# A change to a kernel

A Trainium2 kernel in Tile. Each change is traced through the code before it is run; then its result is given, and at the end why.

## The inputs

From the reference program:

~~~python
D_MODEL = 1024
BATCH = 1
SEQ = 256
DEPTH = 1
HEAD_DIM = 64
MOBA_HEADS = 8
DSA_HEADS = 8
N_HEADS = MOBA_HEADS + DSA_HEADS
MIX_WIDTH = N_HEADS * HEAD_DIM
MOBA_WIDTH = MOBA_HEADS * HEAD_DIM
DSA_WIDTH = DSA_HEADS * HEAD_DIM
MOBA_BLOCK = 256
MOBA_TOPK = 3
IDX_HEADS = 4
IDX_DIM = 64
DSA_TOPK_MAX = 256
N_BUCKETS = 32
MAX_DISTANCE = 4096
PEER_HEADS = 8
PEER_NKEYS = 128
PEER_EXPERTS = PEER_NKEYS * PEER_NKEYS
PEER_DKEY = 256
PEER_TOPK = 16
Q_CHUNK = 128
T_CHUNK = 128
EPS = 1e-6
PROJ_SIZES = (MOBA_WIDTH, MOBA_WIDTH, MOBA_WIDTH, DSA_WIDTH, DSA_WIDTH, DSA_WIDTH,
              IDX_HEADS * IDX_DIM, IDX_DIM, IDX_HEADS)
PROJ_WIDTH = 3 * MOBA_WIDTH + 3 * DSA_WIDTH + IDX_HEADS * IDX_DIM + IDX_DIM + IDX_HEADS
DEPTH_2 = 2
N_MIXERS = 2
ROPE_THETA = 10000.0
NORM_EPS = 1e-6
Q_BLOCK = 128
NSA_Q_HEADS = D_MODEL // HEAD_DIM
NSA_KV_HEADS = 4
NSA_GROUP = NSA_Q_HEADS // NSA_KV_HEADS
CMP_BLOCK = 32
CMP_STRIDE = 16
CMP_HIDDEN = 4 * HEAD_DIM
SEL_BLOCK = 64
def setup_inputs(seed=0):
    out = dict(first_inputs(seed))
    for name, value in second_inputs(seed + 1).items():
        if name != "x":
            out[name + "_2"] = value
    return out
def setup_inputs(seed=0):
    import zlib
    import numpy as np
    out = dict(_drawn_inputs(seed))
    spreads = {}
    factors = {'norm_attn': 7.068,
     'norm_ffn': 6.368,
     'norm_final': 7.559,
     'nsa_phi_b1_2': 44.17,
     'nsa_phi_b2_2': 41.144,
     'swa_sinks_2': 12.721,
     'ada_b_2': 3.611,
     'norm_g_2': 2.931,
     'nsa_cmp_pe_2': 4.271}
    for name, (base, spread) in spreads.items():
        noise = np.random.default_rng([zlib.crc32(name.encode()), seed]).standard_normal(out[name].shape)
        drawn = base * np.exp(spread * noise) if base else spread * noise
        out[name] = __import__('jax').numpy.asarray(drawn.astype(out[name].dtype))
    for name, factor in factors.items():
        out[name] = (out[name] * factor).astype(out[name].dtype)
    return out
~~~

## The kernel

This version passes the check below. Parts that the changes do not touch are left out, as marked.

~~~python
from collections import deque
import numpy as np
import concourse.bass as bass
from concourse import mybir
from concourse._compat import with_exitstack
F32 = mybir.dt.float32
F32R = mybir.dt.float32r
BF = mybir.dt.bfloat16
I32 = mybir.dt.int32
U32 = mybir.dt.uint32
AF = mybir.ActivationFunctionType
OP = mybir.AluOpType
AX = mybir.AxisListType.X
T, KC = 256, 8
BIG, HUGE, EPS = 1e30, 3e38, 1e-6
NE = 128
# ... lines 17 to 23 left out
_P = [("c", 8), ("c2", 8), ("b_ada", 48), ("b_ada2", 96), ("n_attn", 8), ("n_ffn", 8), ("n_fin", 8),
      ("ng2", 64), ("phi_b1", 4), ("b2k", 1), ("b2v", 64), ("pe", 32), ("sinks", 16), ("relT", 16)]
def _cols(spec):
    at, n = {}, 0
    for name, w in spec:
        at[name] = (n, n + w)
        n += w
    return at, n
# ... lines 32 to 34 left out
NCAND = sum((b - a) * n for a, b, n in PAIRS)
@with_exitstack
def two_blocks_kernel(ctx, tc, cst, prm, x_in, pos_in, ada1, ada2, win_f, win_v, wout1, wq, subk, pu, pv,
                      nin_f, nin_v, phi1, phi2, nout, sin_f, sout, mup, mdown, out, dump=None):
    nc = tc.nc
    PE, ACT, DVE, POOL, SP = nc.tensor, nc.scalar, nc.vector, nc.gpsimd, nc.sync
    perm = ctx.enter_context(tc.tile_pool(name="perm", bufs=1))
    psum = ctx.enter_context(tc.tile_pool(name="psum", bufs=1, space=bass.MemoryType.PSUM))
# ... lines 43 to 45 left out
    x = perm.tile([128, KC, T], F32, name="xres")
    y = perm.tile([128, KC, T], F32, name="ybuf")
    hxi = perm.tile([128, KC, T + 2], F32R, name="hhi")
    hxo = perm.tile([128, KC, T + 2], F32R, name="hlo")
# ... lines 50 to 56 left out
    rows = perm.tile([128, 512], F32, name="rows")
    mods = perm.tile([128, 3, 48], F32, name="mods")
# ... lines 59 to 75 left out
    class Arena:
        def __init__(self, start=0, end=NE * T):
            self.at, self.end = start, end
        def __call__(self, *shape):
            n = int(np.prod(shape))
            n += n % 2
            v = big[:, self.at:self.at + n]
            self.at += n
            assert self.at <= self.end, self.at
            return view(v[:, :int(np.prod(shape))], *shape)
        def many(self, count, *shape):
            return [self(*shape) for _ in range(count)]
# ... lines 88 to 91 left out
    def P(name, lo=0, n=None):
        a, b = PC[name]
        return prmt[:, a + lo:b if n is None else a + lo + n]
    def const(dst, name, rows=128, on=SP):
        a, b = CC[name]
        on.dma_start(dst, cst[0:rows, a:b])
    class Ring:
        def __init__(self, views):
            self.v, self.i = list(views), 0
# ... lines 101 to 103 left out
    def bank(tag):
        return psum.tile([128, 512], F32, name=f"ps_{tag}", tag=tag, bufs=1 if tag in "yz" else 2)
    bg, credit = deque(), [0.0]
    def later(cost, fn):
        bg.append((cost, fn))
    def tick(us):
        credit[0] = min(credit[0] + us, us)
        while bg and credit[0] > 0:
            cost, fn = bg.popleft()
            credit[0] -= cost
            fn()
    def drain(left=0):
        while len(bg) > left:
            bg.popleft()[1]()
    fills = deque()
    def fill(n=1):
        for _ in range(n):
            if fills:
                fills.popleft()()
    def flush():
        while fills:
            fills.popleft()()
    def warm(n):
        b = bank("s")
        for _ in range(n):
# ... lines 129 to 147 left out
    class Stream:
        def __init__(self):
            self.loaded = self.done = self.used = self.freed = 0
        def load(self):
            while self.loaded < min(len(plan), self.done + RAW):
                SP.dma_start(wraw[:, self.loaded % RAW], plan[self.loaded])
                self.loaded += 1
        def pieces(self, n=2):
            assert self.done < min(self.loaded, self.freed + RING)
            w, hi, lo = (v[:, self.done % n] for v, n in ((wraw, RAW), (whi, RING), (wlo, RING)))
            def piece(i):
# ... lines 159 to 163 left out
                if i == n:
                    self.done += 1
                    self.load()
            return [lambda i=i: piece(i) for i in range(n + 1)]
        def split(self, upto, n=1):
            self.load()
            while self.done < min(upto, len(plan)):
                for f in self.pieces(n):
                    f()
        def get(self, ahead=3, held=0):
            self.freed = self.used - held
            self.split(self.used + min(ahead, RING - held))
# ... lines 176 to 178 left out
    def lin(ps, ahead=3, n=T):
        w = []
        def part(q):
            if q == 0:
                w.extend(ws.get(ahead=ahead))
            hi, lo = w
            for k in (2 * q, 2 * q + 1):
                c = slice(k * 128, (k + 1) * 128)
                PE.matmul(ps(), hi[:, c], hxi[:, k, 0:n], start=(k == 0), stop=False)
                PE.matmul(ps(), hi[:, c], hxo[:, k, 0:n], start=False, stop=False)
                PE.matmul(ps(), lo[:, c], hxi[:, k, 0:n], start=False, stop=(k == KC - 1))
        return [lambda q=q: part(q) for q in range(4)]
    def lin_pair_q(done, n=2):
        b = []
        def ps(i):
            if not b:
                b.append(bank("mm"))
            return b[0][:, i * T:(i + 1) * T]
        for i in range(n):
            fills.extend(lin(lambda i=i: ps(i)))
        last = fills.pop()
        fills.append(lambda: (last(), done(b[0])))
    def lin_outer(n=2, ext=False):
        if ext:
            b = [bank("mm") for _ in range(n)]
            out, m = [v[:, 0:T + 2] for v in b], T + 2
        else:
            b, m = bank("mm"), T
            out = [b[:, i * T:(i + 1) * T] for i in range(n)]
        w = []
        def part(k):
            if k == 0:
                w.extend(ws.get(ahead=1 if ext else 3, held=i) for i in range(n))
            for i, (hi, lo) in enumerate(w):
# ... lines 213 to 216 left out
                PE.matmul(o, lo[:, c], hxi[:, k, 0:m], start=False, stop=(k == KC - 1), skip_group_check=True)
        return b, deque((lambda k=k: part(k)) for k in range(KC))
    def lin_pair(n=2, us=1.3, outer=False):
        if outer:
            b, parts = lin_outer(n)
            for f in parts:
# ... lines 223 to 225 left out
        b = bank("mm")
# ... lines 227 to 231 left out
    def lin_tok_q(dst):
        b = []
        def part(g):
            if g == 0:
                b.extend(bank("mm") for _ in range(2))
# ... lines 237 to 241 left out
                    PE.matmul(b[tt], hhi[:, k, s], hi[:, c], start=(k == 0), stop=False)
                    PE.matmul(b[tt], hhi[:, k, s], lo[:, c], start=False, stop=False)
                    PE.matmul(b[tt], hlo[:, k, s], hi[:, c], start=False, stop=(k == 7))
            if g == 3:
                for tt in range(2):
                    ACT.activation(dst[:, tt], b[tt], AF.Copy)
        fills.extend([lambda g=g: part(g) for g in range(4)])
    def lin_tok(dst):
        lin_tok_q(dst)
        while fills:
            fill()
            tick(1.3)
    class Acc:
        def __init__(self):
            self.b = [bank("a"), bank("a"), bank("y"), bank("z")]
        def out(self, d):
            return self.b[d // 2][:, (d % 2) * T:(d % 2 + 1) * T]
        def add(self, ah, al, first, last):
            hi, lo = ws.get()
            for d in range(8):
                c, o = slice(d * 128, (d + 1) * 128), self.out(d)
                PE.matmul(o, hi[:, c], ah, start=first and d % 2 == 0, stop=False, skip_group_check=True)
                PE.matmul(o, hi[:, c], al, start=False, stop=False, skip_group_check=True)
                PE.matmul(o, lo[:, c], ah, start=False, stop=last, skip_group_check=True)
    split_i = [0]
    def split_act(a):
        i = split_i[0] % 2
        split_i[0] += 1
        ACT.activation(ahi[:, i], a, AF.Copy)
        DVE.tensor_tensor(alo[:, i], a, ff(ahi[:, i]), op=OP.subtract)
        return ahi[:, i], alo[:, i]
# ... lines 273 to 289 stand in the diff
            k, w = self.i, self.feed.get()
            for c in range(4):
                PE.matmul(self.ps[32 * c:32 * c + 32], self.cnd[:, k:k + 1].to_broadcast([128, 32]),
                          w[c // 2][:, (c % 2) * 512:(c % 2 + 1) * 512],
                          start=(k == 0), stop=(k == KC - 1), skip_group_check=True)
            self.i += 1
# ... lines 296 to 302 stand in the diff
            DVE.tensor_tensor(self.m, ps[:, 0:16], self.b, op=OP.add)
        def steps(self):
            return [self.step] * KC + [self.evac, self.turn]
    class AdaV(Ada):
        def __init__(self, *args, acc, **kw):
            super().__init__(*args, **kw)
            self.acc = acc
        def step(self):
            k, c = self.i, self.cnd[:, self.i:self.i + 1]
            for half, w in enumerate(self.feed.get()):
                a = self.acc[:, half * 1024:(half + 1) * 1024]
                if k == 0:
                    DVE.tensor_scalar(a, w, c, None, op0=OP.mult)
                else:
                    DVE.scalar_tensor_tensor(a, w, c, a, op0=OP.mult, op1=OP.add)
            self.i += 1
        def evac(self):
            ps = bank("s")
            for c in range(4):
                PE.matmul(ps[32 * c:32 * c + 32], ones_m[:, 0:32], self.acc[:, c * 512:(c + 1) * 512],
                          start=True, stop=True, skip_group_check=True)
            ACT.activation(self.rows, ps, AF.Copy, scale=1024.0)
    class Norm:
        def __init__(self, ar):
            self.sq = Ring(ar.many(6, T))
            self.tmp, self.tmp2 = ar(T), ar(T)
        def start(self, tag="s"):
            self.ps = bank(tag)[:, 0:T]
        def square(self, src):
            s = self.sq()
            ACT.activation(s, src, AF.Square)
            return s
        def acc(self, s, k, n=KC):
            PE.matmul(self.ps, ones_m, s, start=(k == 0), stop=(k == n - 1))
        def add(self, src, k):
            self.acc(self.square(src), k)
        def finish(self, dst, scale=1.0):
            v, src = self.tmp, self.ps
            ACT.activation(dst, src, AF.Ln, bias=eps, scale=scale)
            DVE.tensor_scalar(v, src, scale, EPS, op0=OP.mult, op1=OP.add)
# ... lines 343 to 349 left out
    def make_h(nrm, r, b):
# ... lines 351 to 355 left out
        for k in range(KC):
            if k + 1 < KC:
                scaled(k + 1)
            u, c = t[k % 2], b[:, k:k + 1]
            ACT.activation(hhi[:, k], u, AF.Identity, bias=c)
            DVE.scalar_tensor_tensor(hlo[:, k], u, c, ff(hhi[:, k]), op0=OP.add, op1=OP.subtract)
    def add_shift(l, i):
        b = mods[:, 1 + l, 24 * i:8 + 24 * i].unsqueeze(2).to_broadcast([128, KC, 2])
# ... lines 364 to 369 left out
    class Attn:
        def __init__(self, ar):
            self.p, self.pt, self.st = Ring(ar.many(3, 2, 384)), Ring(ar.many(2, 2, 384)), Ring(ar.many(4, 16))
            self.j1 = self.j2 = None
            self.direct, self.kept = False, 0
        def scores(self, j):
            a, b = j["s"] = bank("s"), bank("s")
            PE.matmul(a[:, 0:256], j["q"][:, 0:128], j["kz"][:, :, 0:128], start=True, stop=True)
            PE.matmul(b, j["q"][:, 128:256], flat(j["kz"]), start=True, stop=True)
        def soft(self, j):
# ... lines 380 to 382 left out
            ps = [[a[:, e * 128:(e + 1) * 128], b[:, e * 256:(e + 1) * 256]] for e in range(2)]
            for e in range(2):
                init = j["neg_sink"][e] if "sink" in j else HUGE
                for i in range(2):
                    DVE.tensor_tensor_reduce(p[:, e, QT[i]], nb[e][i], ps[e][i], 1.0, init, OP.add, OP.min,
                                             st[:, 2 * e + i:2 * e + i + 1])
            for e in range(2):
                for i in range(2):
                    c = 2 * e + i
                    ACT.activation(p[:, e, QT[i]], p[:, e, QT[i]], AF.Exp, bias=st[:, c:c + 1], scale=-1.0,
                                   accum_out=st[:, 4 + c:5 + c])
                if "sink" in j:
                    ACT.activation(st[:, 8 + 2 * e:10 + 2 * e], st[:, 2 * e:2 * e + 2], AF.Exp, bias=j["sink"][e])
# ... lines 396 to 409 left out
        def transp(self, j):
            j["b"], j["pt"] = [bank("a"), bank("a")], self.pt()
# ... lines 412 to 420 left out
        def pv(self, j):
            if j["first"]:
                j["y"].append(bank("y"))
# ... lines 424 to 430 left out
            if j["last"]:
# ... lines 432 to 435 left out
                if dump or not self.direct:
# ... lines 437 to 444 left out
        def project(self, n):
            for _ in range(n):
                self.pre[1].popleft()()
        def push(self, j=None, fills=(2, 2), proj=(0, 0)):
            if j:
                self.scores(j)
            fill(fills[0])
            self.project(proj[0])
            if self.j1:
                self.transp(self.j1)
            if j:
                self.soft(j)
            elif self.j1:
                self.evac(self.j1, 1)
            if self.j1:
                self.evac(self.j1, 0)
            tick(1.2)
            fill(fills[1])
            self.project(proj[1])
            if j:
                self.norm(j)
            if self.j2:
                self.pv(self.j2)
            self.j1, self.j2 = j, self.j1
# ... lines 469 to 471 left out
    QT = (slice(0, 128), slice(128, 384))
# ... lines 473 to 476 left out
    cond, mul, iwt, m8, mulp = (aux[:, a:b] for a, b in ((0, 16), (16, 24), (24, 32), (32, 40), (40, 48)))
    ACT.activation(cond, prmt[:, 0:16], AF.Silu)
    ACT.preload_act_table_set(LN_EXP)
    ar = Arena()
# ... lines 481 to 484 left out
    feed = Feed([ada1[i, j] for i in range(3) for j in range(16)], Arena(NE * T - 6144 - 6144).many(6, 1024), 6)
# ... lines 486 to 490 left out
    def bias_rows():
        b = bank("s")
        PE.matmul(b[0:16, 0:T], P("relT")[0:32], oh[0:32], start=True, stop=True)
# ... lines 494 to 501 left out
    def bias_flip(h):
        b = bank("a")
        PE.matmul(b, flip, flat(skew[:, h:h + 2]), start=True, stop=True)
        ACT.activation(flat(nb[:, h:h + 2]), b, AF.Copy)
    nrm.start("mm")
    for k in range(KC):
        nrm.add(x[:, k], k)
    nrm.finish(rv)
    for k in range(KC):
        DVE.tensor_tensor(y[:, k], x[:, k], rv, op=OP.mult)
    ada = Ada(0, 0, cond[:, 0:8], P("b_ada", 0, 16), feed, rows)
    da = None
    for i, f in enumerate(ada.steps()):
        f()
        if i == 2:
            da = bias_rows()
            ws.load()
        if i == 6:
            ws.split(3)
    adas, turns = deque(), deque()
    for s in (1, 2):
        a = Ada(0, s, cond[:, 0:8], P("b_ada", 16 * s, 16), feed, rows).steps()
        adas += a[0:KC]
        turns += a[KC:]
    scale1p(mul, mods[:, 0, 8:16], P("n_attn"))
    for k in range(KC):
        c = slice(k, k + 1)
        ACT.activation(hhi[:, k], y[:, k], AF.Identity, bias=mods[:, 0, c], scale=mul[:, c])
        DVE.tensor_scalar(y[:, k], y[:, k], mul[:, c], mods[:, 0, c], op0=OP.mult, op1=OP.add)
        DVE.tensor_tensor(hlo[:, k], y[:, k], ff(hhi[:, k]), op=OP.subtract)
    iq, ik, ikz, rel = ar(2, T), ar(T), ar(2, T), ar(2, 2 * T)
    wk, selp = ar.many(2, 384), ar(384)
# ... lines 534 to 544 left out
    PE.matmul(nrm.ps, ones_m[0:64], sq[0:64], start=True, stop=True)
    b = bank("a")
# ... lines 547 to 553 left out
    def idx_scores(tt):
        kn, o = 128 * (tt + 1), QT[tt]
        for jp in range(2):
            s = bank("s")[:, 0:2 * kn]
# ... lines 558 to 563 left out
    def idx_round(tt, i):
        o, src, dst = QT[tt], wk[i % 2], wk[(i + 1) % 2]
        DVE.max(m8, src[:, o])
        DVE.match_replace(dst[:, o], m8, src[:, o], -HUGE)
# ... lines 568 to 575 left out
    at = Attn(tm2)
    q_ring, k_ring = Ring(ar.many(2, T)), Ring(ar.many(2, 2, T))
    for v in k_ring.v:
        POOL.memset(v, 0.0)
    assert ar.at <= NE * T - 6144 - 6144, ar.at
    nbs_ring = Ring(tm2.many(2, 2, 384))
    ready = deque()
    def evac_qk(b):
# ... lines 584 to 588 left out
        ready.append((q, kz))
# ... lines 590 to 596 left out
    def t5_job(p):
        q, kz = ready.popleft()
        vt = vm if p < 4 else vd
        c = (p % 4) * 128
        if p < 4:
            bias = [(nb[:, 2 * p + e, 128:T], nb[:, 2 * p + e]) for e in range(2)]
        else:
            t = nbs[p]
            bias = [(t[:, e, QT[0]], t[:, e, QT[1]]) for e in range(2)]
        return dict(q=q, kz=kz, nb=bias, m=p, y=[], first=True, last=True,
# ... lines 607 to 612 left out
    feed.load()
    fill(4)
    for p in range(8):
# ... lines 616 to 621 left out
        if p < 7:
            front = [turns.popleft()] if p == 4 else []
            front.append(adas.popleft())
            rest = [fills.popleft() for _ in range(4)]
            fills.extendleft((front + rest + [adas.popleft()])[::-1])
            at.push(t5_job(p), (4 + len(front), 9 if p == 2 else 5))
        else:
            at.split()
            flush()
            fills.extend(adas)
            at.push(t5_job(p), (1, 1), proj=(2, 2))
        if 3 <= p < 7:
            later(1.1, lambda p=p: add_selection(p + 1))
        if p == 4:
            fills.append(turns.popleft())
        tick(2.4)
    at.push(proj=(1, 1))
    at.push()
    pre = at.pre
    if dump:
        dump("selp", selp)
        dump("y1", y)
    drain()
    def proj(nrm, pre, take):
        pend = []
        for m in range(4):
            if m == 0 and pre:
                b, parts = pre
                for f in parts:
# ... lines 651 to 657 left out
            src = [take(2 * m + i, b[:, i * T:(i + 1) * T]) for i in range(2)]
            pend = [(nrm.square(src[i]), 2 * m + i) for i in range(2)]
# ... lines 660 to 662 left out
    def out_1(k, b):
        DVE.scalar_tensor_tensor(x[:, k], b, mods[:, 0, 16 + k:17 + k], x[:, k], op0=OP.mult, op1=OP.add)
        return x[:, k]
    while turns:
        turns.popleft()()
    scale1p(mul, mods[:, 0, 32:40], P("n_ffn"))
    proj(nrm, pre, out_1)
    warm(12)
    nrm.finish(rv)
    if dump:
        dump("x1", x)
    make_h(nrm, rv, mods[:, 0, 24:32])
    ar = Arena(N1 * T)
# ... lines 676 to 679 left out
    qt_ring, s_ring, s2_ring = Ring(ar.many(2, 2, T)), Ring(ar.many(8, 4, 128)), Ring(ar.many(4, 128))
    top, idx, idxf = ar(2, 8, 2, 16), ar(2, 8, 2, 16).bitcast(U32), ar(2, 8, 2, 16)
    cand, gs, pos = ar(2, 8, NCAND), ar(2, 8, 16), ar(2, 8, 16).bitcast(U32)
    pf, ra, rb, step, dx = (ar(2, 8, 16) for _ in range(5))
    eq, sel, den = ar.many(2, 128, 16), ar(2, 2, 128), ar(2, 2, 8)
    def top16(*jobs):
        jobs = [(src, s2_ring(), val, ind) for src, val, ind in jobs]
        for src, tmp, val, ind in jobs:
            DVE.max(val[:, 0:8], src)
        for src, tmp, val, ind in jobs:
            DVE.max_index(ind[:, 0:8], val[:, 0:8], src)
        for src, tmp, val, ind in jobs:
            DVE.match_replace(tmp[:, 0:src.shape[1]], val[:, 0:8], src, -HUGE)
        for src, tmp, val, ind in jobs:
            DVE.max(val[:, 8:16], tmp[:, 0:src.shape[1]])
        for src, tmp, val, ind in jobs:
            DVE.max_index(ind[:, 8:16], val[:, 8:16], tmp[:, 0:src.shape[1]])
# ... lines 697 to 699 left out
    def scores_of(h, qt):
        b = view(bank("a"), 4, 128)
# ... lines 702 to 740 left out
    def ranks():
# ... lines 742 to 744 left out
        for a, b, n in PAIRS:
            for r in range(a, b):
                starts.append(o)
# ... lines 748 to 774 left out
    def turn(tt):
        b = view(bank("s"), 4, 128)
# ... lines 777 to 794 left out
    def up_block(us=0):
        b = bank("mm")[:, 0:T]
# ... lines 797 to 804 left out
    if dump:
        dump("idx_t", idx_t)
        dump("g_t", g_t)
    yf = flat(y)
    oi_ring = Ring([view(yf[:, i * 512:(i + 1) * 512], 4, 128) for i in range(4)])
    oj_ring = Ring([view(v, 4, 128) for v in (flat(ahi), flat(alo), rows)])
# ... lines 811 to 819 left out
    def gate_products(oj, oi, ts):
        b = view(bank("s"), 4, 128)
# ... lines 822 to 828 left out
    parked, ups = [], deque()
    for tag in ("mm", "mm", "y", "z", "a", "a"):
        pb = bank(tag)
        for i in range(2):
            parked.append(pb[:, i * T:(i + 1) * T])
    gelus = [lambda: None] + [lambda v=v: ACT.activation(v, v, AF.Gelu) for v in parked]
    for v, gelu in zip(parked, gelus):
        sp = []
        for i, f in enumerate(lin(lambda v=v: v, ahead=2)):
# ... lines 838 to 845 left out
            ups.append(step)
    prev, prev2 = None, None
    for g in range(T // 4):
# ... lines 849 to 854 left out
        if ups and g % 4 < 3:
            ups.popleft()()
# ... lines 857 to 861 left out
    if dump:
        dump("gact", act[:, 0:N1])
    tmp_ring = Ring([yf[:, 0:T], yf[:, T:2 * T]])
    ar = Arena(16 * T)
# ... lines 866 to 869 left out
    base = ar.at
    p1, p2, posi = [ar(16, 256), ar(16, 256)], [ar(2, 64), ar(2, 64)], ar(T).bitcast(I32)
    base_nsa = ar.at
    accs = Arena(0, 16 * T).many(2, 2048)
    feed = Feed([ada2[0, i, j] for i in range(3) for j in range(16)], Arena(16 * T).many(4, 1024), 4)
    assert ar.at < 110 * T
    adas = [AdaV(1, s, cond[:, 8:16], P("b_ada2", 16 * s, 16), feed, rows, acc=accs[s % 2]).steps() for s in range(3)]
    turns = deque(f for a in adas for f in a[KC:])
    adas = deque(f for a in adas for f in a[0:KC])
    def rope_tables():
        SP.dma_start(posi, pos_in[0].partition_broadcast(128))
        for dst, name in ((rot, "rot"), (cm, "causal"), (invc, "inv"), (valid, "valid"), (ncmp, "cmp")):
            const(dst, name)
    def rope_tables_1():
        DVE.tensor_copy(ang, posi)
        DVE.tensor_scalar(ang, ang, invc, None, op0=OP.mult)
        two_pi = 2 * np.pi
        magic = 12582912.0
        DVE.tensor_scalar(kk, ang, 1 / two_pi, magic, op0=OP.mult, op1=OP.add)
        DVE.tensor_scalar(kk, kk, magic, None, op0=OP.subtract)
        c1 = 6.28125
        c2 = float(np.float32(np.floor((two_pi - c1) * 2 ** 22) / 2 ** 22))
        c3 = float(np.float32(two_pi - c1 - c2))
        for c in (c1, c2, c3):
            DVE.scalar_tensor_tensor(ang, kk, -c, ang, op0=OP.mult, op1=OP.add)
    def rope_tables_2():
        ACT.activation(sin, ang, AF.Sin, scale=0.5)
        ACT.activation(kk, ang, AF.Sin, scale=0.25)
        ACT.preload_act_table_set(LN_EXP)
    def rope_tables_3():
        DVE.tensor_tensor(cos, sin, sin, op=OP.mult)
        DVE.tensor_scalar(cos, cos, -2.0, 1.0, op0=OP.mult, op1=OP.add)
        DVE.tensor_tensor(kk, kk, kk, op=OP.mult)
        DVE.tensor_scalar(kk, kk, -4.0, 2.0, op0=OP.mult, op1=OP.add)
        DVE.tensor_tensor(sin, sin, kk, op=OP.mult)
    def load_phi(j):
        i, m = divmod(j, 4)
        SP.dma_start(p1[i][:, 4 * m:4 * m + 4], phi1[i, :, 4 * m:4 * m + 4])
        if m == 3:
            SP.dma_start(p2[i], phi2[i])
    ng = lambda l, i: P("ng2", (l * 4 + i) * 8, 8)
# ... lines 911 to 916 stand in the diff
    for i in range(NE):
        u = N1 + NP + i
        if u < NE:
            t = tmp_ring()
            ACT.activation(t, up_block(), AF.Gelu)
            DVE.tensor_tensor(act[:, u], act[:, u], t, op=OP.mult)
        cur, nxt = nxt, (split_act(act[:, i + 1]) if i + 1 < NE else None)
        acc.add(*cur, first=(i == 0), last=(i == NE - 1))
        if i >= 32 and adas and i % 5 in ((0, 2) if u < NE else (0,)):
            adas.popleft()()
            if len(adas) % KC == 0:
                late[i + 1], late[i + 2] = turns.popleft(), turns.popleft()
        for f in (once.get(i), late.get(i)):
            if f:
                f()
    assert not adas and not turns
    scale1p(mul, mods[:, 1, 8:16], ng(0, 0))
    DVE.tensor_tensor(mul, mul, P("n_fin"), op=OP.mult)
    nrm2 = Norm(Arena(0, 16 * T))
    rn, = Arena(15 * T).many(1, T)
    nrm.start()
    nrm2.start()
    add_shift(0, 0)
    ws.split(ws.used + 2, 2)
    first, parts = lin_outer(ext=True)
    def final_sums(k, s, s2):
        split_xh(k)
        nrm2.acc(s2, k)
        nrm.acc(s, k)
        if k > 2:
            parts.popleft()()
    prev = None
    for k in range(KC):
        DVE.scalar_tensor_tensor(x[:, k], acc.out(k), mods[:, 0, 40 + k:41 + k], x[:, k], op0=OP.mult, op1=OP.add)
# ... lines 951 to 954 left out
        ACT.activation(s2, x[:, k], AF.Square, scale=P("n_fin", k, 1))
        prev = (k, nrm.square(x[:, k]), s2)
    final_sums(*prev)
    while parts:
        parts.popleft()()
    ws.split(ws.used + 1)
    DVE.tensor_scalar(nrm.tmp, nrm.ps, EPS, None, op0=OP.add)
    DVE.scalar_tensor_tensor(nrm2.tmp, nrm.tmp, EPS, nrm2.ps, op0=OP.mult, op1=OP.add)
    ACT.activation(rn, nrm2.tmp, AF.Ln)
    nrm2.root(rn)
    if dump:
        dump("cos", cos)
        dump("sin", sin)
    def scales(l, i):
        scale1p(mulp, mods[:, 1 + l, 16 + 24 * i:24 + 24 * i], ng(l, 2 * i + 1))
        l, i = (l, 1) if i == 0 else (l + 1, 0)
        if l < 2:
            scale1p(mul, mods[:, 1 + l, 8 + 24 * i:16 + 24 * i], ng(l, 2 * i))
    def post_norm(parts=None):
        nrm.finish(rv)
        if parts:
# ... lines 976 to 980 left out
        def split_h(k, s):
            split_xh(k)
            nrm.acc(s, k)
            if k > 1:
                parts.popleft()()
        scaled(0)
        prev = None
        for k in range(KC):
            if k + 1 < KC:
                scaled(k + 1)
            DVE.tensor_tensor(x[:, k], x[:, k], t[k % 2], op=OP.add)
            if parts:
# ... lines 993 to 998 left out
        if prev:
            split_h(*prev)
            while parts:
                parts.popleft()()
    def next_products():
        ws.split(ws.used + 2, 2)
        b, parts = lin_outer(ext=True)
        post_norm(parts)
        ws.split(ws.used + 1)
        return b
    def lin_ext(tag="mm", ahead=3):
        b = bank(tag)[:, 0:T + 2]
        for f in lin(lambda: b, ahead, T + 2):
            f()
        return b
    def mixer_out(l, pre):
# ... lines 1015 to 1019 left out
        proj(nrm, pre, take)
        warm(24)
        return next_products()
    def mlp(l, first):
        ar = Arena(base)
        rl, wb, s = Ring(ar.many(6, T)), Ring(ar.many(4, 2)), deque()
# ... lines 1026 to 1028 left out
        def up(banks):
            r = []
            for b in banks:
# ... lines 1032 to 1034 left out
                r.append((t, c))
            for t, c in r:
                ACT.activation(t, t, AF.Relu, bias=c[:, 0:1])
                ACT.activation(t, t, AF.Square)
            s.extend(t for t, c in r)
        first += [lin_ext("a", 2) for _ in range(2)]
        up(first)
        acc = Acc()
        nxt = split_act(s.popleft())
        for i in range(32):
            if i < 28:
                up([lin_ext()])
            cur, nxt = nxt, (split_act(s.popleft()) if s else None)
            acc.add(*cur, first=(i == 0), last=(i == 31))
            if l == 0 and i == 29:
                add_shift(1, 0)
        nrm.start()
        for k in range(KC):
            nrm.add(acc.out(k), k)
            DVE.tensor_scalar(y[:, k], acc.out(k), mulp[:, k:k + 1], None, op0=OP.mult)
        if l == 1:
            return post_norm()
        warm(8)
        return next_products()
    def make_rope(ar, tag):
        tr, t1 = Ring(ar.many(2, T)), Ring(ar.many(2, T))
        def rope(src, dst, tag=tag):
            b = bank(tag)[:, 0:T]
            PE.matmul(b, rot, src, start=True, stop=True)
            u, v = tr(), t1()
            DVE.tensor_tensor(u, src, cos, op=OP.mult)
            DVE.tensor_tensor(v, b, sin, op=OP.mult)
            if isinstance(dst, tuple):
                for e in range(2):
                    r = slice(e * 64, e * 64 + 64)
                    DVE.tensor_tensor(dst[e][r], u[r], v[r], op=OP.add)
            else:
                DVE.tensor_tensor(dst, u, v, op=OP.add)
        return rope
    def make_evac(ar, n):
        raw, wb = Ring(ar.many(n, T)), Ring(ar.many(4, 2))
        def evac(b, scale=1.0, f=AF.Identity):
            r, c = raw(), wb()
            DVE.tensor_tensor(r, b[:, 0:T], rn, op=OP.mult)
            DVE.tensor_scalar(c, b[:, T:T + 2], scale, None, op0=OP.mult)
# ... lines 1080 to 1085 stand in the diff
    raw, evac = make_evac(ar, 6)
    def gates(b):
        gf = evac(b, -1.0, AF.Exp)
# ... lines 1089 to 1095 stand in the diff
        DVE.tensor_scalar(gt[:, 0, 0], gt[:, 0, 0], valid, None, op0=OP.mult)
    x2 = Arena(0, 16 * T).many(2, 5, T)
    ropd = ar(2, T)
    ksz, kwz, vt, qr = ar(2, 2, T), ar(2, 2, T), ar(2, 512), ar(8, T)
# ... lines 1100 to 1114 stand in the diff
        POOL.memset(x2[i][64:128, 0:4, T - 1:T], 0.0)
        POOL.tensor_copy(x2[i][:, 4, 0:32].rearrange("p (a b) -> p a b", b=2)[:, :, 0], P("pe", 16 * i, 16))
    def to_blocks(i, c, r):
        for e in range(2):
            src = r[e * 64:e * 64 + 64]
            POOL.tensor_copy(x2[i][0:64, 2 * c + e], src)
            POOL.tensor_copy(x2[i][64:128, 2 * c + e, 0:T - 1], src[:, 1:T])
    def hidden(i):
        b = view(bank("ya"[i]), 2, 256)
        xv = x2[i].rearrange("p k (n s) -> p k n s", s=16)
        for c in range(2):
            for m in range(16):
                o = 2 * m
                rhs = xv[:, :, 0:15, o] if o < 16 else xv[:, :, 1:16, o - 16]
                PE.matmul(b[:, c, 0:75], p1[i][:, m, c * 128:c * 128 + 128], rhs, start=(m == 0), stop=(m == 15))
        for c in range(2):
            j = slice(2 * i + c, 2 * i + c + 1)
            DVE.tensor_tensor(hb[:, j], b[:, c, 60:61], P("phi_b1", 2 * i + c, 1), op=OP.add)
            ACT.activation(hid[:, i, c], b[:, c, 0:60], AF.Gelu_apprx_tanh, bias=hb[:, j])
    def token_k():
        b = bank("a")
        for e in range(2):
            for c in range(2):
                rhs = hid[:, 0, c].rearrange("p (a e n) -> p a e n", e=2, n=15)[:, :, e]
                PE.matmul(b[e * 64:e * 64 + 64, 0:30], p2[0][:, c], rhs, start=(c == 0), stop=(c == 1))
        for e in range(2):
            r = slice(e * 64, e * 64 + 64)
            ACT.activation(kccz[r, :, e], b[r, 0:30].rearrange("p (a n) -> p a n", a=2), AF.Identity, bias=P("b2k")[r])
    def token_v():
        b = view(bank("a"), 4, 128)
        for g in range(4):
            for s in range(2):
                o = 64 * s + 32 * (g % 2)
                for c in range(2):
                    PE.matmul(b[o:o + 15, g, 0:64], hid[:, 1, c, g * 15:g * 15 + 15], p2[1][:, c],
                              start=(c == 0), stop=(c == 1))
        for g in range(4):
            for s in range(2):
                o = 64 * s + 32 * (g % 2)
                DVE.tensor_tensor(vbd[o:o + 15, g // 2, s, (g % 2) * 64:(g % 2) * 64 + 64], b[o:o + 15, g, 0:64],
                                  P("b2v")[o:o + 15], op=OP.add)
    def evac_q(m):
        def done(b):
            r = [raw(), raw()]
            for i in range(2):
# ... lines 1160 to 1166 stand in the diff
    r = [evac(b) for b in first]
    nrm.finish(rv)
    for c in range(2):
        later(1.1, lambda c=c, r=r: rope(r[c], ropd[:, c], "a"))
    for c in range(2):
        later(1.0, lambda c=c, r=r: to_blocks(1, c, r[2 + c]))
    for c in range(2):
        later(1.0, lambda c=c: to_blocks(0, c, ropd[:, c]))
    for dst in (ksz, kwz):
        for c in range(2):
            r = evac(lin_ext())
            tick(2.2)
            later(1.4, lambda c=c, r=r, dst=dst: rope(r, (dst[:, c, 0], dst[:, c, 1]), "a"))
    g = gates(lin_ext())
    for m in range(2):
        evac_q1(m, lin_ext(), "a")
        if m == 0:
            tick(2.2)
    make_h(nrm, rn, mods[:, 1, 0:8])
    hidden(1)
    gates_t(g)
    hidden(0)
    ACT.preload_act_table_set(LN_EXP)
    drain()
    lin_tok_q(vt)
    fill(2)
    token_v()
    fill()
    token_k()
    flush()
    if dump:
        dump("kccz", kccz)
        dump("vbd", vbd)
    def compressed(n):
        b = bank("mm")[:, 0:120].rearrange("p (t s n) -> p t s n", t=2, s=4)
# ... lines 1202 to 1206 left out
            DVE.tensor_tensor(dd[:, tt], b[:, tt], ncmp[:, tt * 15:tt * 15 + 15].unsqueeze(1).to_broadcast([128, 4, 15]),
                              op=OP.add)
        nm, dn, sc = cs[:, 0], cs[:, 1], cs[:, 2]
        df = dd.rearrange("p t s n -> p (t s) n")
        def per_head(v):
            return v.rearrange("p t s -> p (t s)").unsqueeze(2).to_broadcast([128, 8, 15])
        DVE.tensor_reduce(nm, dd, axis=AX, op=OP.min)
        DVE.tensor_tensor(df, df, per_head(nm), op=OP.subtract)
        ACT.activation(dd, dd, AF.Exp, scale=-1.0)
        DVE.tensor_reduce(dn, dd, axis=AX, op=OP.add)
        DVE.reciprocal(sc, dn)
        DVE.tensor_tensor(sc, sc, gt[:, :, 0, 4 * n:4 * n + 4], op=OP.mult)
        DVE.tensor_tensor(pc.rearrange("p t s n -> p (t s) n")[:, :, 0:15], df, per_head(sc), op=OP.mult)
    def compressed_t(n):
        b = bank("mm")
        for tt in range(2):
            PE.transpose(b[:, tt * 128:tt * 128 + 128], pc[:, tt].rearrange("p a b -> p (a b)"), ident)
        ACT.activation(pct[:, n], b[:, 0:T], AF.Copy)
    at = Attn(Arena(0, 16 * T))
    cm_nb = [(cm[:, 128:T], cm)] * 2
    def nsa_jobs(m):
        yb, c = [], m // 4
        def pre(b):
            PE.matmul(b[:, 0:T], vbd[:, c, m % 2], pct[:, m // 2], start=True, stop=False, skip_group_check=True)
        r = []
        for br, kz in ((1, ksz), (2, kwz)):
            o = (br - 1) * 256 + c * 128
            j = dict(q=qr[:, m], kz=kz[:, c], nb=cm_nb, m=m, y=yb, first=(br == 1), last=(br == 2),
                     v=[[vt[:, i, o + e * 64:o + e * 64 + 64] for i in range(2)] for e in range(2)],
                     gate=gt[:, :, br, 2 * m:2 * m + 2].rearrange("p t e -> p e t"))
            if br == 1:
# ... lines 1238 to 1248 stand in the diff
    fill(4)
    for n in range(4):
        if n < 2:
            lin_pair_q(evac_q(n + 2))
        compressed(n)
# ... lines 1254 to 1284 stand in the diff
    first = mlp(0, first)
# ... lines 1286 to 1292 stand in the diff
    raw, evac = make_evac(ar, 8)
    kz, vt, qr, rn = ar(2, T), ar(2, 128), ar(8, T), ar(T)
    POOL.memset(kz, 0.0)
    nrm.finish(rn)
    first += [lin_ext("a", 2) for _ in range(2)]
    r = [evac(b) for b in first[0:2]]
    def swa_v():
        b = bank("y")
        for tt in range(2):
            PE.transpose(b[:, tt * 128:tt * 128 + 128], r[1][:, tt * 128:tt * 128 + 128], ident)
        ACT.activation(flat(vt), b[:, 0:T], AF.Copy)
    later(1.2, lambda: rope(r[0], (kz[:, 0], kz[:, 1]), "a"))
    for m in range(2):
# ... lines 1306 to 1311 stand in the diff
                    v=[[vt[:, i, e * 64:e * 64 + 64] for i in range(2)] for e in range(2)],
                    neg_sink=[nsink[:, 2 * m + e:2 * m + e + 1] for e in range(2)],
                    sink=[P("sinks", 2 * m + e, 1) for e in range(2)])
    def lin_q(m):
        b = []
        def ps():
            if not b:
                b.append(bank("mm")[:, 0:T + 2])
            return b[0]
        fills.extend(lin(ps, n=T + 2))
        f = fills.pop()
        fills.append(lambda: (f(), evac_q1(m, b[0])))
    for m in range(2, 8):
        lin_q(m)
    fill(2)
    for _ in range(4):
        tick(1.2)
        fill()
# ... lines 1330 to 1344 stand in the diff
    mlp(1, first)
def _constants():
    f = np.float32
    c = np.zeros((128, C_N), f)
    def put(name, v):
        a, b = CC[name]
        c[:v.shape[0], a:b] = v
    i = np.arange(128)
    put("ident", np.eye(128, dtype=f))
    put("ones", np.full((128, 128), 1 / 1024, f))
    put("iota", np.broadcast_to(i.astype(f), (128, 128)))
    put("pick", np.eye(128, dtype=f)[:, 0:128:32])
    put("flip", np.eye(128, dtype=f)[::-1])
    rot = np.zeros((128, 128), f)
    for m in range(128):
        if m % 64 < 32:
            rot[m + 32, m] = -1
        else:
            rot[m - 32, m] = 1
    put("rot", rot)
    q, k = i[:, None], np.arange(256)[None, :] - 128
    put("causal", np.where(k > q, f(BIG), f(0)))
    put("window", np.where((k > q) | (q - k >= 128), f(BIG), f(0)))
    n = np.arange(15)[None, :]
    cmp_ = np.concatenate([np.where(16 * n + 31 <= t0 + q, f(0), f(BIG)) for t0 in (0, 128)], 1)
    put("cmp", cmp_)
    put("valid", (q >= 31).astype(f))
    inv = (f(1.0) / (f(10000.0) ** (np.arange(0, 64, 2, dtype=f) / f(64)))).astype(f)
    put("inv", inv[i % 32][:, None])
    d = 255 - np.arange(256)
# ... lines 1375 to 1390 left out
def _layout(i):
# ... lines 1392 to 1400 left out
    put("b_ada2", _vec(i["ada_b_2"].reshape(-1)))
# ... lines 1402 to 1429 left out
    r = {
# ... lines 1431 to 1434 left out
        "ada2": np.stack([_adaw(i["ada_w_2"][l]) for l in range(2)]),
# ... lines 1436 to 1453 left out
def kernel(**inputs):
# ... lines 1455 to 1459 left out
    for name, a in _layout(inputs).items():
        arrays[f"{name}_dram"] = a = np.ascontiguousarray(a)
        args.append(nc.dram_tensor(f"{name}_dram", a.shape, mybir.dt.from_np(a.dtype), kind="ExternalInput").ap())
# ... lines 1463 to 1468 left out
~~~

## The check

Each version is built for the chip and then run in the instruction-level simulator with its race detector on. The run must end, and the outputs must be finite and agree with the reference within bounds. A version can fail by a data race, a semaphore race, a deadlock, NaN or inf, wrong values, a read of memory that it has not written, or a refusal by the build. The simulator fills memory that was never written with NaN and refuses most reads of bytes that still belong to an earlier tile. Tile gives a tile its slot at its first write; tiles of one tag take their slots in the order in which the code first writes them, while other ready work may be reordered; a deadlock over slots is found when the kernel is built.

## Change 1, to the kernel above

~~~diff
--- before.py
+++ after.py
@@ -273,17 +273,17 @@
     class Feed:
         def __init__(self, src, slots, ahead):
             self.src, self.slots, self.ahead, self.w = deque(src), Ring(slots), ahead, deque()
-        def load(self):
-            while len(self.w) < self.ahead and self.src:
+        def load(self, n=None):
+            while len(self.w) < (n or self.ahead) and self.src:
                 self.w.append(self.slots())
                 SP.dma_start(self.w[-1], self.src.popleft())
         def get(self):
             self.load()
             return [self.w.popleft() for _ in range(2)]
     class Ada:
-        def __init__(self, l, s, cnd, bias, feed, rows):
+        def __init__(self, l, s, cnd, bias, feed, rows, tag="s"):
             self.m, self.cnd, self.b, self.i = mods[:, l, 16 * s:16 * s + 16], cnd, bias, 0
-            self.feed, self.rows = feed, rows
+            self.feed, self.rows, self.tag = feed, rows, tag
         def step(self):
             if self.i == 0:
                 self.ps = bank("z")
@@ -296,7 +296,7 @@
         def evac(self):
             ACT.activation(self.rows, self.ps, AF.Copy)
         def turn(self):
-            ps = bank("s")
+            ps = bank(self.tag)
             for a in range(4):
                 PE.matmul(ps[:, 0:16].rearrange("p (c a) -> p a c", a=4)[:, a], self.rows[:, a * 128:(a + 1) * 128],
                           pick4, start=True, stop=True)
@@ -911,6 +911,8 @@
     once = {NE - 13: rope_tables, NE - 10: rope_tables_1, NE - 7: rope_tables_2, NE - 4: rope_tables_3}
     for j in range(8):
         once[66 + 6 * j if j else 116] = lambda j=j: load_phi(j)
+    for j in range(4):
+        once[20 + 4 * j] = lambda j=j: feed.load(j + 1)
     late = {}
     acc = Acc()
     nxt = split_act(act[:, 0])
@@ -1080,6 +1082,19 @@
             ACT.activation(r, r, f, bias=c[:, 0:1], scale=scale)
             return r
         return raw, evac
+    def ada_fills(l, parts, slots):
+        feed = Feed([ada2[l - 1, s, j] for s in parts for j in range(16)], slots, len(slots))
+        feed.load()
+        r = deque()
+        for s in parts:
+            a = Ada(l, s, cond[:, 8:16], P("b_ada2", 48 * (l - 1) + 16 * s, 16), feed, rows, "z").steps()
+            r += a[0:KC - 1] + [lambda a=a: (a[KC - 1](), a[KC]())] + a[KC + 1:]
+        return r
+    def push(at, adas, j=None, n=(0, 0), proj=(0, 0), m=(1, 1)):
+        new = [[adas.popleft() for _ in range(min(k, len(adas)))] for k in m]
+        rest = [fills.popleft() for _ in range(min(sum(n), len(fills)))]
+        fills.extendleft((new[0] + rest[0:n[0]] + new[1] + rest[n[0]:])[::-1])
+        at.push(j, (len(new[0]) + n[0], len(new[1]) + n[1]), proj)
     ar = Arena(base_nsa)
     rope = make_rope(ar, "mm")
     gt = ar(2, 3, 16)
@@ -1089,7 +1104,7 @@
         DVE.tensor_scalar(gf, gf, 1.0, None, op0=OP.add)
         return gf
     def gates_t(gf):
-        b = bank("z")
+        b = bank("mm")
         for tt in range(2):
             PE.transpose(b[:, tt * 48:tt * 48 + 48], gf[0:48, tt * 128:tt * 128 + 128], ident[0:48, 0:48])
         DVE.reciprocal(gt.rearrange("p t a b -> p (t a b)"), b[:, 0:96])
@@ -1100,15 +1115,7 @@
     hid, hb, kccz, vbd = ar(2, 2, 60), ar(4), ar(2, 2, 15), ar(2, 2, 128)
     pc, cs = ar(2, 4, 32), ar(3, 2, 4)
     dd, pct = ar(2, 4, 15), ar(4, T)
-    feed = Feed([ada2[1, i, j] for i in range(3) for j in range(16)], ar.many(5, 1024), 5)
-    feed.load()
-    adas, tail = deque(), []
-    for s in range(3):
-        a = Ada(2, s, cond[:, 8:16], P("b_ada2", 48 + 16 * s, 16), feed, rows).steps()
-        for i in range(KC):
-            adas.append(lambda f=tail[i:i + 1] + a[i:i + 1]: [g() for g in f])
-        tail = a[KC:]
-    adas += tail
+    adas = ada_fills(2, (0, 1), ar.many(5, 1024))
     for v in (ksz, kwz, kccz, vbd, pc, x2[0][:, 4], x2[1][:, 4]):
         POOL.memset(v, 0.0)
     for i in range(2):
@@ -1160,7 +1167,7 @@
                 ACT.activation(r[i], b[:, i * T:(i + 1) * T], AF.Copy, scale=-0.125)
                 later(0.5, lambda i=i: rope(r[i], qr[:, 2 * m + i]))
         return done
-    def evac_q1(m, b, tag="z"):
+    def evac_q1(m, b, tag="mm"):
         r = evac(b, -0.125)
         later(1.2, lambda: rope(r, qr[:, m], tag))
     first += [lin_ext("a", 2) for _ in range(2)]
@@ -1238,11 +1245,6 @@
                 j["pre"] = pre
             r.append(j)
         return r
-    def push(j, n=(0, 0), proj=(0, 0)):
-        new = [[adas.popleft()] if adas else [] for _ in range(2)]
-        rest = [fills.popleft() for _ in range(min(sum(n), len(fills)))]
-        fills.extendleft((new[0] + rest[0:n[0]] + new[1] + rest[n[0]:])[::-1])
-        at.push(j, (len(new[0]) + n[0], len(new[1]) + n[1]), proj)
     for k in range(KC):
         later(0.4, lambda k=k: DVE.scalar_tensor_tensor(x[:, k], x[:, k], P("n_fin", k, 1), rv, op0=OP.mult, op1=OP.mult))
     lin_pair_q(evac_q(1))
@@ -1254,31 +1256,31 @@
         fill(1)
         jobs = nsa_jobs(2 * n) + nsa_jobs(2 * n + 1)
         if n < 2:
-            push(jobs[0], (3, 0))
+            push(at, adas, jobs[0], (3, 0), m=(0, 1))
             compressed_t(n)
-            push(jobs[1], (1, 1))
-            push(jobs[2], (1, 0))
-            push(jobs[3], (1, 0))
+            push(at, adas, jobs[1], (1, 1), m=(0, 1))
+            push(at, adas, jobs[2], (1, 0), m=(0, 1))
+            push(at, adas, jobs[3], (1, 0), m=(0, 1))
         elif n == 2:
-            push(jobs[0], (3, 0))
+            push(at, adas, jobs[0], (3, 0), m=(1, 0))
             compressed_t(n)
             at.split()
-            push(jobs[1], proj=(1, 0))
-            push(jobs[2], proj=(1, 0))
-            push(jobs[3], proj=(1, 1))
+            push(at, adas, jobs[1], proj=(1, 0), m=(1, 0))
+            push(at, adas, jobs[2], proj=(1, 0), m=(1, 0))
+            push(at, adas, jobs[3], proj=(1, 1), m=(1, 0))
         else:
-            push(jobs[0])
+            push(at, adas, jobs[0], m=(1, 0))
             compressed_t(n)
-            push(jobs[1], proj=(1, 0))
-            push(jobs[2])
-            push(jobs[3], proj=(1, 0))
+            push(at, adas, jobs[1], proj=(1, 0), m=(1, 0))
+            push(at, adas, jobs[2], m=(1, 0))
+            push(at, adas, jobs[3], proj=(1, 0), m=(1, 0))
         drain()
-    at.push()
-    at.push()
+    push(at, adas)
+    push(at, adas)
+    assert not adas
     if dump:
         dump("y2", y)
         dump("xa", x)
-        dump("mods", mods)
     first = mixer_out(0, at.pre)
     if dump:
         dump("x2", x)
@@ -1286,7 +1288,7 @@
     if dump:
         dump("x3", x)
     ar = Arena(base)
-    rope = make_rope(ar, "z")
+    rope = make_rope(ar, "mm")
     sw, nsink = ar(T), ar(16)
     const(sw, "window")
     DVE.tensor_scalar(nsink, P("sinks"), -1.0, None, op0=OP.mult)
@@ -1306,6 +1308,7 @@
         evac_q1(m, first[2 + m], "a")
     later(1.2, swa_v)
     at = Attn(ar)
+    adas = ada_fills(2, (2,), ar.many(5, 1024))
     sw_nb = [(sw[:, 128:T], sw)] * 2
     def swa_job(m):
         return dict(q=qr[:, m], kz=kz, nb=sw_nb, m=m, y=[], first=True, last=True,
@@ -1330,15 +1333,17 @@
     steps = [(2, 2), (2, 2), (2, 2), (2, 2), (2, 0)]
     for m in range(8):
         if m < 5:
-            at.push(swa_job(m), steps[m])
+            push(at, adas, swa_job(m), steps[m])
         else:
             if m == 5:
                 at.split()
-            at.push(swa_job(m), proj=((1, 2), (0, 1), (0, 1))[m - 5])
-    at.push(proj=(0, 1))
-    at.push(proj=(0, 1))
+            push(at, adas, swa_job(m), proj=((1, 2), (0, 1), (0, 1))[m - 5])
+    push(at, adas, proj=(0, 1))
+    push(at, adas, proj=(0, 1))
+    assert not adas
     if dump:
         dump("y3", y)
+        dump("mods", mods)
     first = mixer_out(1, at.pre)
     if dump:
         dump("x4", x)
~~~

### Trace

1. The hunks, in order.
   - `Feed.load(n=None)`: partial prefetch. `Ada` gains `tag="s"`, used by `turn` for its PSUM bank.
   - `once[20 + 4 * j]`: four early loads into the feed slots inside `big`.
   - New `ada_fills` (tag "z" for `turn`) and outer `push(at, adas, ...)`.
   - `gates_t`: bank "z" becomes "mm".
   - NSA: `adas` is built for parts 0 and 1 only, with five 1024-wide slots.
   - `evac_q1` default tag: "z" becomes "mm".
   - NSA pushes get new `m` counts. The last two `at.push()` become `push(at, adas)`, and an assert is added.
   - SWA: `make_rope(ar, "mm")`, part 2 in five more slots, and pushes through `push`.
   - The dump of `mods` moves.

2. Early loads. This feed's slots are `Arena(16 * T).many(4, 1024)`. Slot j is `big` columns 4096+1024j to 5120+1024j, which is `act` rows 16+4j to 19+4j at 256 columns each. Do they overwrite rows still needed?
   - Trip i=20 loads slot 0, rows 16..19. `split_act(act[:, i + 1])` read row 19 at i=18.
   - Trip 24: slot 1, rows 20..23, last read at i=22.
   - Trip 32: slot 3, rows 28..31, last read at i=30.
   - The writes to `act[:, u]` are at u = N1+NP+i, ahead of i.
   - Every reader is emitted earlier, so the DMA is made to wait for it. The question closes.

3. Trip 32 may also run an `adas` step, since 32 % 5 is 2.
   - That step comes before `once`. `get` tops `w` up from 3 to 4 with slot 3 and pops slots 0 and 1, and DVE reads them.
   - `load(4)` then finds `len(w)` 2 and refills slots 0 and 1 behind those reads. The ring order stays 2, 3, 0, 1.
   - If no step runs, `load(4)` adds only slot 3. Both paths keep the FIFO.
   - Key clash in `once`? The other keys are 72, 78, ..., 108, then 116, and 115, 118, 121, 124. None is 20, 24, 28 or 32.
   - The lambda's `feed` is resolved at call time. It is still this Feed, because the `feed` in `ada_fills` is local.

4. The `AdaV` objects of this loop pass no tag, so `turn` stays on "s". That matters, because `Acc` holds "z" through the whole loop. `super().__init__(*args, **kw)` accepts the default.

5. Contents of `ada_fills`. `steps()` is eight steps, evac, turn. The new list is `a[0:7]`, one lambda for `a[7]` and `a[8]`, and `a[9:]`: 9 entries.
   - `a=a` binds each part.
   - The source is `ada2[l - 1, s, j]` with l=2, so ada2[1]. The bias offset is 48+16s and the destination is `mods[:, 2, 16s:16s+16]`. These match the removed block.
   - Each part makes 8 gets of 2, which is 16 loads from 16 sources. Parts 0 and 1 use 32.

6. Does every Ada entry of NSA get out? With `m=(0, 1)` n=0 and n=1 take 8. With `m=(1, 0)` n=2 and n=3 take 8. That is 16 of 18. The first tail `push(at, adas)` has m=(1,1) and takes 2, so `assert not adas` holds.

7. The old tail `at.push()` ran up to (2, 2) fills and the new one runs only Ada entries. Are ordinary fills stranded?
   - `lin_pair_q` adds 8: its last part is popped and wrapped, not dropped. `fill(4)` leaves 4.
   - n=0: +8, `fill(1)` gives 11, and the pushes take 3+2+1+1=7, leaving 4. n=1 is the same, leaving 4.
   - n=2: `fill(1)` leaves 3, and the push with (3, 0) takes 3. Zero remain, and n=3 adds none. Nothing is stranded.

8. SWA fills. Six `lin_q` calls give 24. `fill(2)` and four `fill()` leave 18. The steps take 4+4+4+4+2 = 18. From m=5 the queue is empty, so replacing the default (2, 2) with (0, 0) loses nothing. Part 2 has 9 entries at two per push, done by the fifth push, so the second assert holds. No ordinary fill moves across a `tick`, so the rope of q7 is emitted where it was.

9. Bank "z" has one buffer. Can an Ada hold it while another "z" tile must be written first?
   - Step 0 writes it, and evac in the eighth entry reads it last. `turn` then takes "z" in the ninth entry, after evac.
   - The next part's step 0 follows the turn's DVE read.
   - In SWA the former "z" users were `make_rope(ar, "z")` and the `evac_q1` default. Both now use "mm", and `swa_v` uses "y".
   - The `Acc` of `mlp(0)` has its readers in `nrm.add(acc.out(k), k)` and the `y` copy, all emitted earlier. The next `Acc` comes after the assert.
   - Parts of Attn are left out. Its printed banks are "s", "a" and "y". An Ada already held "z" across its pushes in the first attention and in NSA. Whether an unseen SWA-only line takes "z" is not visible.

10. Bank "mm" has two buffers. In SWA a `lin_q` in progress holds one, and a rope from `tick` takes the other until `DVE.tensor_tensor(v, b, sin)`.
    - Two ropes in one tick reuse the second buffer in turn, and neither needs the unfinished linear.
    - `lin_q` evacuates in its last fill before the next one opens a bank.
    - After `at.split()` at m=5, `pre` from `lin_outer` can hold one, but the linears are finished by step 8. A late rope has the other.
    - `gates_t` on "mm" runs when each `lin_ext` result already has its evac emitted, and its own bank is freed by the reciprocal and whatever else reads it there. No cycle.

11. Late part 2: who reads `mods[:, 2, 32:48]` before SWA?
    - `add_shift(1, 0)` in `mlp(0)` reads columns 0..7, and `scales(0, 1)` reads 8..15 of that layer. Both are in part 0.
    - Gate 16..23 and shift 24..31 are part 1, also made in NSA.
    - Columns 32..39 are read by `scales(1, 0)` and 40..47 by `scales(1, 1)`. The call sites are left out, but these belong to `mixer_out(1, ...)` and `mlp(1, ...)`, after the second assert.

12. SWA space in `big`, in elements.
    - Rope 1024, `sw` 256, `nsink` 16, evac 2048+8, `kz` 512, `vt` 256, `qr` 2048, `rn` 256, Attn 2304+1536+64: 10328. With the slots (5120) the total is 15448.
    - NSA bounds `base`. `base_nsa` is base+8704. Rope 1024, `gt` 96, evac at least 1544, `ropd` 512, `ksz` and `kwz` 2048, `vt` 1024, `qr` 2048, the small tiles with `pct` 2240 and the slots 5120 come to 15656.
    - The passing assert at 32768 gives base ≤ 8408, so SWA ends by 23856. It fits with wide margin.
    - The slots lie above every SWA allocation. Their old contents are NSA or MLP scratch, whose readers are emitted earlier, and tables such as `cos` sit below `base`.

13. `rows`: evac writes it and the very next Ada entry, `turn`, reads it on PE. No other printed SWA line writes `rows`. `cond`, `pick4` and the bias were already read from persistent places in earlier phases. Operands are fp32 views as before. The four `turn` matmuls each start their own columns and never accumulate. By the Trainium skill's PSUM page `first_mm` clears bits and not data, so sharing the bank leaves their values whole.

14. Weighing. No fault was found. The riskiest new access is the "z" accumulator kept open across the SWA pushes. It is closed by the two rope tags moved to "mm" and by evac preceding `bank(self.tag)`. The remaining doubt is in omitted Attn and `mixer_out` lines. The forecast is that the version passes.

Verdict before the run: it passes the check (chance of passing: 88 in 100).

### Result

The version passed the check.

## Why change 1 passed

A near version deadlocked:

~~~text
DeadlockException: Deadlock detected!
Tile ps_s_12343 (needed by I-12344, InstMatmult from kernel.py::301) is waiting for a slot of tag 's' of pool 'psum' (bufs=2); all of that tag's slots are held by ps_s_12339, ps_s_12340.
If the tiles on a line above must be live at the same time, raise bufs= for their tag or give some of them another tag.
  line 1471, in kernel: with _tile.TileContext(nc) as tc:
~~~

From that version to this one:

~~~diff
--- before.py
+++ after.py
@@ -282,7 +282,7 @@
             return [self.w.popleft() for _ in range(2)]
     class Ada:
-        def __init__(self, l, s, cnd, bias, feed, rows):
+        def __init__(self, l, s, cnd, bias, feed, rows, tag="s"):
             self.m, self.cnd, self.b, self.i = mods[:, l, 16 * s:16 * s + 16], cnd, bias, 0
-            self.feed, self.rows = feed, rows
+            self.feed, self.rows, self.tag = feed, rows, tag
         def step(self):
             if self.i == 0:
@@ -297,5 +297,5 @@
             ACT.activation(self.rows, self.ps, AF.Copy)
         def turn(self):
-            ps = bank("s")
+            ps = bank(self.tag)
             for a in range(4):
                 PE.matmul(ps[:, 0:16].rearrange("p (c a) -> p a c", a=4)[:, a], self.rows[:, a * 128:(a + 1) * 128],
@@ -1086,11 +1086,9 @@
         feed = Feed([ada2[l - 1, s, j] for s in parts for j in range(16)], slots, len(slots))
         feed.load()
-        r, tail = deque(), []
+        r = deque()
         for s in parts:
-            a = Ada(l, s, cond[:, 8:16], P("b_ada2", 48 * (l - 1) + 16 * s, 16), feed, rows).steps()
-            for i in range(KC):
-                r.append(lambda f=tail[i:i + 1] + a[i:i + 1]: [g() for g in f])
-            tail = a[KC:]
-        return r + deque(tail)
+            a = Ada(l, s, cond[:, 8:16], P("b_ada2", 48 * (l - 1) + 16 * s, 16), feed, rows, "z").steps()
+            r += a[0:KC - 1] + [lambda a=a: (a[KC - 1](), a[KC]())] + a[KC + 1:]
+        return r
     def push(at, adas, j=None, n=(0, 0), proj=(0, 0), m=(1, 1)):
         new = [[adas.popleft() for _ in range(min(k, len(adas)))] for k in m]
@@ -1284,5 +1282,4 @@
         dump("y2", y)
         dump("xa", x)
-        dump("mods", mods)
     first = mixer_out(0, at.pre)
     if dump:
@@ -1347,4 +1344,5 @@
     if dump:
         dump("y3", y)
+        dump("mods", mods)
     first = mixer_out(1, at.pre)
     if dump:
~~~

`Attn.push` calls `scores`, which takes both "s" banks (`j["s"] = bank("s"), bank("s")`). It then runs `fill(fills[0])`, and only afterwards calls `soft`, which reads them. An Ada entry in that first group must not ask for "s".

In the near version the two-part list has 18 entries, and entry 9 (from 0) holds part 0's `turn` with part 1's second step. The eight pushes with `m=(0, 1)` use entries 0 to 7. Those with `m=(1, 0)` put entries 8 to 15 in the first group, so entry 9's `bank("s")` falls between `scores` and `soft`. The message fits: ps_s_12343 waits while ps_s_12339 and ps_s_12340 hold the tag. Line 301 is the matmul in `turn`. The message names no push, but its numbers follow the code: two "s" tiles (12339, 12340), room for the two matmuls of `scores`, then the tile of `turn` (12343) and its matmul (12344).

Before the change, turns sat at entries 9, 17 and 25. All are odd, so they ran in the second group, after `soft`.

Now `turn` takes "z" through `bank(self.tag)`. "z" has one buffer, so the regrouping matters too: `(a[KC - 1](), a[KC]())` evacuates the accumulator before `turn`, and the next part's step 0 comes after it. Under the old grouping part 1's accumulator would hold "z" first (not run). The rule on slots and write order per tag comes from the check's text and the message.

On a chip. No chip run of this version is shown, and a pass in the simulator leaves that open.

The trace in hindsight. The forecast was right. Step 9 decided it: the "z" order of steps, evac, `turn` and next step 0 is recounted and holds. The trace never asked why `turn` left "s", nor noticed that entry 8 now runs between `scores` and `soft`, where both "s" banks are held. Steps 6, 7, 8, 11 and 12 recount correctly. Steps 9, 11 and 14 leaned partly on omitted `Attn` and `mixer_out` lines. The pass settles in the simulator the doubt about an unseen SWA use of "z".

To carry over. When background work is redistributed among the gaps of an attention push, list for each entry the pool tags it opens and the banks held in that gap. With a one-buffer tag, check also that the previous tile's last read is emitted before the next tile of that tag.
